# Batch-norm matmul: weight load moved to fp32 HWDGE staging with on-chip bf16 casts, and the opening matmul schedule reordered

A Trainium2 kernel in Tile, reviewed for correctness before it was run.

## The reference

~~~python
import numpy as np
def setup_inputs():
    batch, m, k, n = 16, 512, 1024, 768
    return {
        "x": np.random.randn(batch, m, k).astype(np.float32),
        "weight": np.random.randn(k, n).astype(np.float32),
        "gamma": np.ones(n, dtype=np.float32),
        "beta": np.zeros(n, dtype=np.float32),
        "eps": np.float32(1e-5),
    }
def reference(x: np.ndarray, weight: np.ndarray, gamma: np.ndarray,
              beta: np.ndarray, eps: float) -> np.ndarray:
    y = np.matmul(x, weight)
    mean = np.mean(y, axis=(0, 1), keepdims=True)
    var = np.var(y, axis=(0, 1), keepdims=True)
    y_norm = (y - mean) / np.sqrt(var + eps)
    return (gamma * y_norm + beta).astype(np.float32)
import numpy as _np_drawn
_drawn = setup_inputs
def setup_inputs():
    _np_drawn.random.seed(243028848)
    return _drawn()
~~~

## The kernel before

This version passed the check below.

~~~python
from contextlib import ExitStack
import concourse.bass as bass
import concourse.tile as tile
from concourse import bass_utils, mybir
from concourse.masks import make_identity
from concourse._compat import with_exitstack
@with_exitstack
def kernel_body(
    ctx: ExitStack,
    tc: tile.TileContext,
    x: bass.AP,
    weight: bass.AP,
    gamma: bass.AP,
    beta: bass.AP,
    eps: float,
    out: bass.AP,
):
    nc = tc.nc
    f32 = mybir.dt.float32
    bf16 = mybir.dt.bfloat16
    AF = mybir.ActivationFunctionType
    ALU = mybir.AluOpType
    B, M0, K = x.shape
    Kw, N = weight.shape
    assert K == Kw
    M = B * M0
    P = 128
    NT = N // P
    KQ = K // 4
    CH = 512
    RT = CH // P
    C = M // CH
    QR = 256
    QPC = CH // QR
    JW = KQ // 64
    WAKE = 30
    FILL = 8
    EARLY = 5
    SHORT = 2
    GA = 3
    COLS = (0, 5, 10, 15)
    NA = GA * P
    PAD = 29
    WIDE = 7
    HELD = 1
    GY = 3
    x_flat = x.flatten_outer_dims()
    out_flat = out.flatten_outer_dims()
    singles = ctx.enter_context(tc.tile_pool(name="singles", bufs=1))
    xtpool = ctx.enter_context(tc.tile_pool(name="xtpool", bufs=C - EARLY))
    ypool = ctx.enter_context(tc.tile_pool(name="ypool", bufs=C + (NT - GA) * 2 + 1))
    sqpool = ctx.enter_context(tc.tile_pool(name="sqpool", bufs=4))
    psum = ctx.enter_context(tc.tile_pool(name="psum", bufs=8, space=bass.MemoryType.PSUM))
    last = {}
    def seq(bi):
        ins = bi.ins
        prev = last.get(ins.engine)
        if prev is not None:
            tc.add_manual_dep(
                ins, prev,
                mybir.DependencyInfo(mybir.DependencyClass.NoSync, mybir.DependencyReason.DATA),
                reason="order",
            )
        last[ins.engine] = ins.name
        return bi
    RING = 3 * CH // 32 * KQ // 2
    gamma_sb = singles.tile([P, NT], f32)
    beta_sb = singles.tile([P, NT], f32)
    scale = singles.tile([P, NT], f32)
    shift = singles.tile([P, NT], f32)
    ident = singles.tile([P, P], bf16)
    ring = singles.tile([P, RING], f32)
    w_sb = singles.tile([P, JW, 2, N], bf16)
    eps_sb = singles.tile([P, 1], f32)
    seq(nc.vector.memset(eps_sb, float(eps)))
    idle_sb = sqpool.tile([P, CH], bf16, tag="sq")
    seq(nc.vector.memset(idle_sb, 0.0))
    ones = singles.tile([P, P], f32)
    seq(nc.vector.memset(ones, 1.0 / M))
    full = singles.tile([P, P], f32)
    seq(nc.vector.memset(full, 1.0))
    sum1 = singles.tile([P, NA], f32)
    sum2 = singles.tile([P, NA], f32)
    sum3 = singles.tile([P, NA], f32)
    for acc in (sum1, sum2, sum3):
        seq(nc.vector.memset(acc, 0.0))
    stats = singles.tile([P, GA * len(COLS) + (NT - GA) * C + PAD, 6], f32)
    ngamma = singles.tile([P, NT], f32)
    nscale = singles.tile([P, 1], f32)
    fin = singles.tile([P, 21], f32)
    msq = singles.tile([P, GA], f32)
    mv = singles.tile([P, NT, 2], f32)
    std = singles.tile([P, NT], f32)
    tmp = singles.tile([P, NT], f32)
    rstd = singles.tile([P, 1], f32)
    warm = singles.tile([P, 1], f32)
    seq(nc.scalar.activation(warm, eps_sb, AF.Sqrt))
    xs, xT, py, ygrp, yrow, ops, ost, aff = {}, {}, {}, {}, {}, {}, {}, {}
    turns = []
    head = [0]
    def piece(words):
        if head[0] + words > RING:
            head[0] = 0
        head[0] += words
        return ring[:, head[0] - words:head[0]]
    def load_affine():
        seq(nc.vector.memset(gamma_sb, 0.0))
        seq(nc.vector.memset(beta_sb, 0.0))
        for nt in range(NT):
            seq(nc.sync.dma_start(gamma_sb[:, nt:nt + 1], gamma[nt * P:(nt + 1) * P, None]))
            seq(nc.sync.dma_start(beta_sb[:, nt:nt + 1], beta[nt * P:(nt + 1) * P, None]))
    def load_w(jw, jw1):
        rows = weight.rearrange("(i jw c e) n -> i c jw (e n)", i=4, jw=JW, e=2)
        dst = w_sb.rearrange("p jw e n -> p jw (e n)")
        for i in range(4):
            seq(nc.gpsimd.dma_start(dst[32 * i:32 * i + 32, jw:jw1], rows[i, :, jw:jw1]))
    def wake(count):
        idle_ps = psum.tile([P, CH], f32, tag="b")
        for _ in range(count):
            seq(nc.tensor.matmul(idle_ps, idle_sb[:, 0:P], idle_sb, start=True, stop=True))
    def load_x(m0, rows):
        x_bf = piece(rows // 32 * KQ // 2).bitcast(bf16).rearrange("p (t k) -> p t k", k=KQ)
        xs[m0] = x_bf
        src = x_flat[m0:m0 + rows].rearrange("(t r) k -> r t k", r=32)
        for i in range(4):
            seq(nc.gpsimd.dma_start(x_bf[32 * i:32 * i + 32], src[:, :, KQ * i:KQ * (i + 1)]))
    def turn_x(m0, t0, jw0=0, jw1=JW):
        c, half = divmod((m0 + 32 * t0) // QR, QPC)
        if c not in xT:
            xT_sb = xtpool.tile([P, JW, CH, 2], bf16, tag="xT")
            xT[c] = xT_sb
        src = xs[m0][:, t0:t0 + QR // 32].rearrange("p t k -> p (t k)").bitcast(f32)
        src = src.rearrange("p (t jw c) -> p t jw c", jw=JW, c=32)
        dst = xT[c].rearrange("p jw m e -> p (jw m e)").bitcast(f32)
        dst = dst.rearrange("p (jw q t r) -> p q t jw r", jw=JW, q=QPC, r=32)
        seq(nc.vector.transpose(dst[:, half, :, jw0:jw1], src[:, :, jw0:jw1]))
    def bank(key):
        if key not in py:
            y_ps = psum.tile([P, CH], f32, tag="b")
            py[key] = y_ps
        return py[key]
    def mm_rows(c, s, jws=range(JW)):
        y_ps = bank(("row", c, s))[:, 0:NA]
        for jw in jws:
            for e in range(2):
                seq(nc.tensor.matmul(
                    y_ps, xT[c][:, jw, s * P:(s + 1) * P, e], w_sb[:, jw, e, 0:NA],
                    start=(jw == 0 and e == 0), stop=(jw == JW - 1 and e == 1),
                    skip_group_check=True,
                ))
    def mm(nt, c, jws=range(JW), q0=0, q1=QPC):
        y_ps = bank((nt, c))[:, q0 * QR:q1 * QR]
        for jw in jws:
            for e in range(2):
                seq(nc.tensor.matmul(
                    y_ps, w_sb[:, jw, e, nt * P:(nt + 1) * P], xT[c][:, jw, q0 * QR:q1 * QR, e],
                    start=(jw == 0 and e == 0 and q0 == 0), stop=(jw == JW - 1 and e == 1),
                    skip_group_check=True,
                ))
                if turns:
                    turn_one()
    def square(c, s):
        sq_sb = sqpool.tile([P, NA], f32, tag="sq")
        py["sq", c, s] = sq_sb
        seq(nc.scalar.activation(sq_sb, py["row", c, s][:, 0:NA], AF.Square))
    def add_squares(c, s):
        eng, acc = (nc.vector, sum3) if s == RT - 1 and c < C - 3 else (nc.gpsimd, sum2)
        seq(eng.tensor_add(acc, acc, py.pop(("sq", c, s))))
    def add_rows(c, s):
        seq(nc.vector.tensor_add(sum1, py["row", c, s][:, 0:NA], sum1))
    def keep_rows(c, s):
        if c not in yrow:
            y_sb = ypool.tile([P, RT, NA], bf16, tag="y")
            yrow[c] = y_sb
        seq(nc.scalar.copy(yrow[c][:, s], py.pop(("row", c, s))[:, 0:NA]))
    def merge_rows():
        seq(nc.gpsimd.tensor_add(sum2, sum2, sum3))
    def sums_rows():
        tot_ps = psum.tile([P, CH], f32, tag="b")
        aff["tot"] = tot_ps
        for i, acc in enumerate((sum1, sum2)):
            for a in range(GA):
                seq(nc.tensor.matmul(
                    tot_ps[:, i * GA + a:i * GA + a + 1], acc[:, a * P:(a + 1) * P], ones[:, 0:1],
                    start=True, stop=True, skip_group_check=True,
                ))
    def affine_rows():
        g = slice(0, GA)
        mean, var = mv[:, g, 0], mv[:, g, 1]
        share = len(COLS) / C
        for nt in range(GA):
            seq(nc.vector.bn_aggr(mv[:, nt, :], stats_of(nt)))
        seq(nc.vector.tensor_mul(msq, mean, mean))
        seq(nc.vector.tensor_add(var, var, msq))
        seq(nc.vector.scalar_tensor_tensor(
            mean, mean, share, aff["tot"][:, 0:GA], op0=ALU.mult, op1=ALU.add))
        seq(nc.vector.tensor_mul(msq, mean, mean))
        seq(nc.vector.scalar_tensor_tensor(
            var, var, share, aff["tot"][:, GA:2 * GA], op0=ALU.mult, op1=ALU.add))
        seq(nc.vector.tensor_sub(var, var, msq))
        seq(nc.vector.tensor_scalar(var, var, 0.0, None, op0=ALU.max))
        seq(nc.scalar.activation(std[:, g], var, AF.Sqrt, bias=eps_sb, scale=1.0))
        seq(nc.vector.tensor_mul(tmp[:, g], mean, gamma_sb[:, g]))
        seq(nc.vector.reciprocal(std[:, g], std[:, g]))
        seq(nc.vector.tensor_mul(scale[:, g], std[:, g], gamma_sb[:, g]))
        diag = piece(2 * NA).rearrange("p (i a n) -> p i a n", i=2, n=P)
        aff["diag"] = diag
        for a in range(GA):
            seq(nc.vector.tensor_scalar(diag[:, 0, a], ident, scale[:, a:a + 1], None, op0=ALU.mult))
        seq(nc.vector.tensor_mul(tmp[:, g], tmp[:, g], std[:, g]))
        seq(nc.vector.tensor_sub(shift[:, g], beta_sb[:, g], tmp[:, g]))
    def shift_diag():
        for a in range(GA):
            seq(nc.vector.tensor_scalar(
                aff["diag"][:, 1, a], ident, shift[:, a:a + 1], None, op0=ALU.mult))
    def spread_rows(i):
        a_ps = psum.tile([P, CH], f32, tag="b")
        aff[i] = a_ps[:, 0:NA]
        seq(nc.tensor.matmul(aff[i], full, aff["diag"][:, i], start=True, stop=True))
        if i == 1:
            seq(nc.scalar.copy(sum1, aff[i]))
    def norm_rows(c, s):
        if c >= WIDE and s:
            o_sb = ypool.tile([P, 2, NA], f32, tag="y")
        else:
            o_sb = piece(2 * NA).rearrange("p (s n) -> p s n", n=NA)
        ost["row", c, s] = o_sb
        seq(nc.vector.tensor_mul(
            o_sb, yrow[c][:, s:s + 2], aff[0][:, None, :].to_broadcast([P, 2, NA]),
        ))
    def shift_rows(c, s):
        o_sb = ost["row", c, s]
        seq(nc.gpsimd.tensor_add(o_sb, o_sb, sum1[:, None, :].to_broadcast([P, 2, NA])))
    def store_rows(c, s):
        m0 = c * CH + s * P
        seq(nc.sync.dma_start(
            out_flat[m0:m0 + 2 * P, 0:NA].rearrange("(s p) n -> p s n", p=P),
            ost.pop(("row", c, s)),
        ))
    def y(nt, c):
        key, i = ((nt, c // GY), c % GY) if nt >= GA else ((0, c), nt)
        if key not in ygrp:
            y_sb = ypool.tile([P, GY, CH], bf16, tag="y")
            ygrp[key] = y_sb
        return ygrp[key][:, i]
    def stats_of(nt):
        if nt < GA:
            return stats[:, nt * len(COLS):(nt + 1) * len(COLS)]
        return stats[:, GA * len(COLS) + (nt - GA) * C:GA * len(COLS) + (nt - GA + 1) * C]
    def bn(nt, c):
        if (nt, c) == (NT - 1, C - 2):
            seq(nc.vector.bn_stats(fin[:, 3:9], py[nt, c]))
            return
        i = c if nt >= GA else COLS.index(c)
        seq(nc.vector.bn_stats(stats_of(nt)[:, i, :], py[nt, c]))
    def sum_up():
        seq(nc.vector.memset(fin[:, 0:1], float((C - 2) * CH)))
        seq(nc.vector.bn_aggr(fin[:, 1:3], stats_of(NT - 1)[:, 0:C - 2]))
        seq(nc.vector.tensor_scalar(
            fin[:, 2:3], fin[:, 2:3], float((C - 2) * CH), None, op0=ALU.mult))
    def mm_half(q):
        y_ps = psum.tile([P, CH], f32, tag="b")
        py["half", q] = y_ps[:, 0:QR]
        for jw in range(JW):
            for e in range(2):
                seq(nc.tensor.matmul(
                    y_ps[:, 0:QR], w_sb[:, jw, e, (NT - 1) * P:NT * P],
                    xT[C - 1][:, jw, q * QR:(q + 1) * QR, e],
                    start=(jw == 0 and e == 0), stop=(jw == JW - 1 and e == 1),
                ))
    def bn_half(q):
        seq(nc.vector.bn_stats(fin[:, 9 + 6 * q:15 + 6 * q], py["half", q]))
    def keep_half(q):
        seq(nc.scalar.copy(y(NT - 1, C - 1)[:, q * QR:(q + 1) * QR], py.pop(("half", q))))
    def keep(nt, c):
        seq(nc.scalar.copy(y(nt, c), py.pop((nt, c))))
    def negate_gamma():
        seq(nc.vector.tensor_scalar(ngamma, gamma_sb, -1.0, None, op0=ALU.mult))
    def finish_var(nt):
        one = slice(nt, nt + 1)
        seq(nc.vector.bn_aggr(mv[:, nt, :], stats_of(nt)))
        seq(nc.scalar.activation(std[:, one], mv[:, nt, 1:2], AF.Sqrt, bias=eps_sb, scale=1.0))
        seq(nc.vector.reciprocal(rstd, std[:, one]))
    def finish_affine(nt):
        one = slice(nt, nt + 1)
        seq(nc.scalar.activation(nscale, rstd, AF.Identity, scale=ngamma[:, one]))
        seq(nc.scalar.activation(scale[:, one], rstd, AF.Identity, scale=gamma_sb[:, one]))
        seq(nc.scalar.activation(
            shift[:, one], mv[:, nt, 0:1], AF.Identity, bias=beta_sb[:, one], scale=nscale))
    def finish(nt):
        one = slice(nt, nt + 1)
        src = stats_of(nt) if nt < NT - 1 else fin
        seq(nc.vector.bn_aggr(mv[:, nt, :], src))
        seq(nc.scalar.activation(std[:, one], mv[:, nt, 1:2], AF.Sqrt, bias=eps_sb, scale=1.0))
        seq(nc.vector.scalar_tensor_tensor(
            tmp[:, one], mv[:, nt, 0:1], -1.0, gamma_sb[:, one], op0=ALU.mult, op1=ALU.mult,
        ))
        seq(nc.vector.reciprocal(rstd, std[:, one]))
        seq(nc.vector.tensor_mul(scale[:, one], rstd, gamma_sb[:, one]))
        seq(nc.vector.scalar_tensor_tensor(
            shift[:, one], tmp[:, one], rstd, beta_sb[:, one], op0=ALU.mult, op1=ALU.add,
        ))
    def norm(nt, c, eng):
        if eng == "act":
            seq(nc.scalar.activation(
                y(nt, c), y(nt, c), AF.Identity,
                bias=shift[:, nt:nt + 1], scale=scale[:, nt:nt + 1],
            ))
        else:
            seq((nc.vector if eng == "dve" else nc.gpsimd).tensor_scalar(
                y(nt, c), y(nt, c), scale[:, nt:nt + 1], shift[:, nt:nt + 1],
                op0=ALU.mult, op1=ALU.add,
            ))
    def turn_y(nts, m0, tiles):
        o_ps = psum.tile([P, tiles, len(nts), P], bf16, tag="b")
        ops[nts, m0] = o_ps
        for s in range(tiles):
            c, i = divmod(m0 // P + s, RT)
            for a, nt in enumerate(nts):
                turns.append(((nts, m0), o_ps[:, s, a], y(nt, c)[:, i * P:(i + 1) * P]))
    def turn_one():
        _, dst, src = turns.pop(0)
        seq(nc.tensor.transpose(dst, src, ident))
    def out_copy(nts, m0, eng, late=False):
        while any(k == (nts, m0) for k, _, _ in turns):
            turn_one()
        src = ops.pop((nts, m0)).rearrange("p s a n -> p s (a n)")
        tiles, cols = src.shape[1:]
        if late:
            o_sb = xtpool.tile([P, tiles, cols], f32, tag="xT")
        else:
            o_sb = piece(tiles * cols).rearrange("p (s n) -> p s n", n=cols)
        ost[nts, m0] = o_sb
        if eng == "act":
            seq(nc.scalar.copy(o_sb, src))
        else:
            seq(nc.vector.tensor_copy(o_sb, src))
    def store(nts, m0, tiles):
        seq(nc.sync.dma_start(
            out_flat[m0:m0 + tiles * P, nts[0] * P:(nts[-1] + 1) * P].rearrange(
                "(s p) n -> p s n", p=P),
            ost.pop((nts, m0)),
        ))
    events = []
    def at(t, fn, *args):
        events.append((t, len(events), fn, args))
    Q_US, MM_US, ROW_US = 2.7, 1.75, 1.31
    t = 1.0
    arrive = {}
    order = [("x", 0), ("w", 0, 1), ("x", 1), ("w", 1, 2), ("w", 2, 4)]
    order += [("x", q) for q in range(2, SHORT * QPC)] + [("c", c) for c in range(SHORT, C)]
    for kind, n, *n1 in order:
        if kind == "w":
            at(t, load_w, n, *n1)
            t += 2.1 * (n1[0] - n)
            arrive["w", n] = t + 3.5
            if n1[0] == JW:
                at(t, make_identity, nc, ident)
            continue
        rows = QR if kind == "x" else CH
        m0 = n * rows
        if m0 == M // 2:
            at(t, load_affine)
        at(t if n < SHORT + 2 else t - 2.0, load_x, m0, rows)
        t += Q_US * rows / QR
        for i in range(rows // QR):
            tx = t + 3.2 + 1.3 * i
            if m0 < CH:
                at(tx, turn_x, m0, 0, 0, JW // 2)
                at(tx + 0.1, turn_x, m0, 0, JW // 2, JW)
            else:
                at(tx, turn_x, m0, i * QR // 32)
            for s in range(QR // P):
                arrive[(m0 + i * QR) // P + s] = tx + 1.3
    at(1.0, wake, WAKE)
    pe = 0.0
    def rows_unit(c, s, jws=range(JW), span=ROW_US):
        nonlocal pe
        pe = max(pe, arrive[c * RT + s])
        at(pe, mm_rows, c, s, jws)
        pe += span
        if jws[-1] == JW - 1:
            at(pe + 0.2, square, c, s)
            at(pe + 0.7, add_rows, c, s)
            at(pe + 0.9, add_squares, c, s)
            at(pe + 1.6, keep_rows, c, s)
    def unit(nt, c, span, jws=range(JW)):
        nonlocal pe
        pe = max(pe, arrive[c * RT + RT - 1])
        at(pe, mm, nt, c, jws)
        pe += span
        if jws[-1] == JW - 1:
            at(pe + 0.2, bn, nt, c)
            at(pe + 1.0, keep, nt, c)
    def part(w, q0, q1, jws):
        nonlocal pe
        pe = max(pe, arrive["w", w], arrive[q1 * QR // P - 1])
        for nt in range(NT):
            at(pe, mm, nt, 0, jws, q0, q1)
            pe += MM_US * len(jws) / JW * (q1 - q0) / QPC
    part(0, 0, 1, [0])
    at(pe, wake, FILL)
    part(0, 1, 2, [0])
    part(1, 0, 2, [1])
    pe = max(pe, arrive["w", 2])
    for nt in range(NT):
        unit(nt, 0, MM_US / 2, [2, 3])
    for c in range(1, C):
        if c in COLS:
            for nt in range(GA):
                unit(nt, c, MM_US)
                if c == C - 1 and nt == 1:
                    at(pe, sums_rows)
        else:
            for s in range(RT):
                rows_unit(c, s)
        if c < EARLY:
            for nt in range(GA, NT):
                unit(nt, c, MM_US)
        if c == C - 3:
            at(pe + 2.0, merge_rows)
    S = pe
    at(S - 30.0, negate_gamma)
    at(S + 0.9, affine_rows)
    at(S + 2.4, shift_diag)
    at(S + 4.4, spread_rows, 0)
    at(S + 5.6, spread_rows, 1)
    for nt in range(GA):
        at(S + 5.0, norm, nt, 0, "dve")
    ga = tuple(range(GA))
    tr, tk = S + 4.7, S + 6.3
    for c in range(C):
        if c in COLS:
            for nt in range(GA):
                if c:
                    at(tk - 3.4 + 0.8 * nt, norm, nt, c, "act")
            for s in range(0, RT, 2):
                at(tk + 0.7 * s, turn_y, ga, c * CH + s * P, 2)
                at(tk + 0.7 * s + 1.9, out_copy, ga, c * CH + s * P, "act")
                at(tk + 0.7 * s + 2.7, store, ga, c * CH + s * P, 2)
            tk += 9.6 if c else 7.2
        else:
            for s in range(0, RT, 2):
                at(tr, norm_rows, c, s)
                at(tr + 1.1, shift_rows, c, s)
                at(tr + 3.0, store_rows, c, s)
                tr += 1.85
    def outputs(nt, t0, step):
        for b in range(C // 2):
            tb = t0 + step * b
            if nt == NT - 2 and b >= C // 2 - HELD:
                held.append(b)
                continue
            for i in range(2):
                at(tb - 2.2 + 0.5 * i, norm, nt, 2 * b + i, "act" if tb < tr + 2.0 and i == 0 else "dve")
            at(tb, turn_y, (nt,), 2 * b * CH, 2 * RT)
            at(tb + 2.2, out_copy, (nt,), 2 * b * CH, "act")
            at(tb + 2.3, store, (nt,), 2 * b * CH, 2 * RT)
    def held_outputs(nt, t0):
        for i, b in enumerate(held):
            for j in range(2):
                at(t0 - 3.0 + 0.4 * (2 * i + j), norm, nt, 2 * b + j, "dve")
            at(t0 + 0.05, turn_y, (nt,), 2 * b * CH, 2 * RT)
            at(t0 + 0.7 + 0.1 * i, out_copy, (nt,), 2 * b * CH, "act")
            at(t0 + 0.75 + 0.1 * i, store, (nt,), 2 * b * CH, 2 * RT)
    def last_outputs(nt, t0):
        for c in range(C):
            tb = t0 + 0.6 * c
            at(tb - 1.2, norm, nt, c, "dve")
            at(tb, turn_y, (nt,), c * CH, RT)
            at(tb + 0.5, out_copy, (nt,), c * CH, "act", True)
            at(tb + 0.6, store, (nt,), c * CH, RT)
    held = []
    halves = [range(JW // 2), range(JW // 2, JW)]
    for nt in range(GA, NT):
        for c in range(EARLY, C):
            if (nt, c) == (NT - 1, C - 1):
                for q in range(QPC):
                    at(pe, mm_half, q)
                    pe += 0.9
                    at(pe + 0.2, bn_half, q)
                    at(pe + (0.4 if q == 0 else 1.0), keep_half, q)
                at(pe - 2.4, sum_up)
                continue
            for jws in halves:
                unit(nt, c, MM_US / 2 + (0.12 if nt == GA else 0.17), jws)
        if nt < NT - 1:
            at(pe + 0.55, finish_var, nt)
            at(pe + 1.6, finish_affine, nt)
        else:
            at(pe + 0.55, finish, nt)
        if nt == GA:
            outputs(nt, S + 37.0, 2.3)
        elif nt < NT - 1:
            outputs(nt, pe + 4.6, 1.85)
        else:
            held_outputs(nt - 1, pe)
            last_outputs(nt, pe + 3.0)
    events.sort(key=lambda e: e[:2])
    for _, _, fn, args in events:
        fn(*args)
_INS = ['x', 'weight', 'gamma', 'beta', 'eps']
_OUTS = [((16, 512, 768), 'float32')]
_NUMBERS = {'eps': 9.999999747378752e-06}
def kernel(**inputs):
    import numpy as _np
    import concourse.bacc as _bacc
    import concourse.tile as _tile
    from concourse import mybir as _mybir
    from concourse.bass_utils import run_bass_kernel_spmd as _run
    nc = _bacc.Bacc("TRN2", target_bir_lowering=False, num_devices=1)
    arrays, args = {}, []
    for name in _INS:
        if name in _NUMBERS:
            args.append(_NUMBERS[name])
            continue
        a = _np.ascontiguousarray(inputs[name])
        if a.dtype.kind in "iu":
            a = a.astype(_np.int64)
        arrays[f"in_{name}_dram"] = a
        args.append(nc.dram_tensor(f"in_{name}_dram", a.shape, _mybir.dt.from_np(a.dtype), kind="ExternalInput").ap())
    for i, (shape, dtype) in enumerate(_OUTS):
        dt = _mybir.dt.from_np(_np.dtype(dtype))
        args.append(nc.dram_tensor(f"out_{i}_dram", shape, dt, kind="ExternalOutput").ap())
    with _tile.TileContext(nc) as tc:
        kernel_body(tc, *args)
    r = _run(nc, [arrays], core_ids=[0])
    got = tuple(r.results[0][f"out_{i}_dram"] for i in range(len(_OUTS)))
    return got[0]
~~~

## The change

The weight no longer goes through casting DMAs on the GpSimd queue, where it competed with the loads of `x`. Four fp32 slabs arrive on the sync queue into tiles borrowed from the `xT` slots. ScalarE and VectorE cast them to bf16 in `w_sb`, and a small GpSimd copy of slab `GATE` holds the later `x` loads back until that slab has landed. The opening matmuls now run three weight slabs on the first half of chunk 0, then the same three on the second half, and finish with the last slab over the whole chunk.

~~~diff
--- before.py
+++ after.py
@@ -33,9 +33,10 @@
     QR = 256
     QPC = CH // QR
     JW = KQ // 64
     WAKE = 30
-    FILL = 8
+    FILL = 4
+    GATE = 2
     EARLY = 5
     SHORT = 2
     GA = 3
     COLS = (0, 5, 10, 15)
@@ -94,9 +95,9 @@
     tmp = singles.tile([P, NT], f32)
     rstd = singles.tile([P, 1], f32)
     warm = singles.tile([P, 1], f32)
     seq(nc.scalar.activation(warm, eps_sb, AF.Sqrt))
-    xs, xT, py, ygrp, yrow, ops, ost, aff = {}, {}, {}, {}, {}, {}, {}, {}
+    ws, xs, xT, py, ygrp, yrow, ops, ost, aff = {}, {}, {}, {}, {}, {}, {}, {}, {}
     turns = []
     head = [0]
     def piece(words):
         if head[0] + words > RING:
@@ -108,13 +109,23 @@
         seq(nc.vector.memset(beta_sb, 0.0))
         for nt in range(NT):
             seq(nc.sync.dma_start(gamma_sb[:, nt:nt + 1], gamma[nt * P:(nt + 1) * P, None]))
             seq(nc.sync.dma_start(beta_sb[:, nt:nt + 1], beta[nt * P:(nt + 1) * P, None]))
-    def load_w(jw, jw1):
-        rows = weight.rearrange("(i jw c e) n -> i c jw (e n)", i=4, jw=JW, e=2)
-        dst = w_sb.rearrange("p jw e n -> p jw (e n)")
+    def load_w(jw):
+        w_f = xtpool.tile([P, 4, NA + 16], f32, tag="xT")
+        ws[jw] = w_f
+        rows = weight.rearrange("(i jw c e) (h n) -> i jw c (e h) n", i=4, jw=JW, e=2, h=2)
         for i in range(4):
-            seq(nc.gpsimd.dma_start(dst[32 * i:32 * i + 32, jw:jw1], rows[i, :, jw:jw1]))
+            seq(nc.sync.dma_start(w_f[32 * i:32 * i + 32, :, 0:NA], rows[i, jw]))
+    def cast_w(jw):
+        dst = w_sb[:, jw].rearrange("p e (h n) -> p (e h) n", h=2)
+        seq(nc.scalar.copy(dst[:, 0:2], ws[jw][:, 0:2, 0:NA]))
+        if jw == GATE:
+            seq(nc.gpsimd.tensor_copy(dst[:, 3, NA - 32:NA], ws[jw][:, 3, NA - 32:NA]))
+            seq(nc.vector.tensor_copy(dst[:, 2], ws[jw][:, 2, 0:NA]))
+            seq(nc.vector.tensor_copy(dst[:, 3, 0:NA - 32], ws[jw][:, 3, 0:NA - 32]))
+        else:
+            seq(nc.vector.tensor_copy(dst[:, 2:4], ws[jw][:, 2:4, 0:NA]))
     def wake(count):
         idle_ps = psum.tile([P, CH], f32, tag="b")
         for _ in range(count):
             seq(nc.tensor.matmul(idle_ps, idle_sb[:, 0:P], idle_sb, start=True, stop=True))
@@ -346,26 +357,25 @@
         events.append((t, len(events), fn, args))
     Q_US, MM_US, ROW_US = 2.7, 1.75, 1.31
     t = 1.0
     arrive = {}
-    order = [("x", 0), ("w", 0, 1), ("x", 1), ("w", 1, 2), ("w", 2, 4)]
-    order += [("x", q) for q in range(2, SHORT * QPC)] + [("c", c) for c in range(SHORT, C)]
-    for kind, n, *n1 in order:
-        if kind == "w":
-            at(t, load_w, n, *n1)
-            t += 2.1 * (n1[0] - n)
-            arrive["w", n] = t + 3.5
-            if n1[0] == JW:
-                at(t, make_identity, nc, ident)
-            continue
+    WCAST = (7.5, 10.5, 14.0, 17.5)
+    for jw in range(JW):
+        at(0.5, load_w, jw)
+        at(WCAST[jw], cast_w, jw)
+    at(13.0, make_identity, nc, ident)
+    order = [("x", q) for q in range(SHORT * QPC)] + [("c", c) for c in range(SHORT, C)]
+    for kind, n in order:
+        if (kind, n) == ("x", 2):
+            t = 14.1
         rows = QR if kind == "x" else CH
         m0 = n * rows
         if m0 == M // 2:
             at(t, load_affine)
         at(t if n < SHORT + 2 else t - 2.0, load_x, m0, rows)
         t += Q_US * rows / QR
         for i in range(rows // QR):
-            tx = t + 3.2 + 1.3 * i
+            tx = {0: 9.6, QR: 15.3}.get(m0, t + 3.2 + 1.3 * i)
             if m0 < CH:
                 at(tx, turn_x, m0, 0, 0, JW // 2)
                 at(tx + 0.1, turn_x, m0, 0, JW // 2, JW)
             else:
@@ -391,21 +401,22 @@
         pe += span
         if jws[-1] == JW - 1:
             at(pe + 0.2, bn, nt, c)
             at(pe + 1.0, keep, nt, c)
-    def part(w, q0, q1, jws):
+    def part(q0, q1, jws):
         nonlocal pe
-        pe = max(pe, arrive["w", w], arrive[q1 * QR // P - 1])
+        pe = max(pe, arrive[q1 * QR // P - 1], WCAST[jws[0]] + 0.8)
         for nt in range(NT):
             at(pe, mm, nt, 0, jws, q0, q1)
             pe += MM_US * len(jws) / JW * (q1 - q0) / QPC
-    part(0, 0, 1, [0])
+    for jw in range(JW - 1):
+        part(0, 1, [jw])
     at(pe, wake, FILL)
-    part(0, 1, 2, [0])
-    part(1, 0, 2, [1])
-    pe = max(pe, arrive["w", 2])
+    for jw in range(JW - 1):
+        part(1, 2, [jw])
+    pe = max(pe, WCAST[JW - 1] + 0.8)
     for nt in range(NT):
-        unit(nt, 0, MM_US / 2, [2, 3])
+        unit(nt, 0, MM_US / 4, [JW - 1])
     for c in range(1, C):
         if c in COLS:
             for nt in range(GA):
                 unit(nt, c, MM_US)
~~~

## The check

The check is the build for the chip, then a run in the instruction-level simulator with its race detector on. The run must end, and the outputs must be finite and agree with the reference within bounds. The ways it can end:

A. it passes
B. a data race: two accesses to the same memory (SBUF, PSUM or DRAM) that nothing orders, a PSUM bank conflict among them
C. a semaphore race: a wait that different increments can meet, or an increment or clear that is not ordered with a wait and can change what the wait sees
D. deadlock or hang: instructions wait on each other for ever, whether the build finds the cycle, the simulator stops, or the run times out
E. NaN or inf turns up in an output or on the way
F. wrong values: finite, but they differ from the reference by more than the check allows
G. a read of memory that was never written or still holds another tile's data, or an access out of bounds
H. the build refuses the kernel: no space, an operand or instruction that the hardware rules do not allow, or a check of the builder such as low-precision accumulation
I. the chip stops the program with an error

## The review, before the run

**Staging slots.** This place deserves the least trust, because `w_f` shares tag `"xT"` with tiles that fill the pool later.
- The pool has `C - EARLY` = 11 slots of 4·512·2·2 = 8192 B. A `w_f` takes 4·400·4 = 6400 B, so the slot size does not grow.
- First-write order is w0..w3, then xT0..xT15. Tiles xT0..xT6 fill the other seven slots.
- xT7 needs one staging slot back. The casts stand at 7.5 to 17.5 in the event list, and the first `turn_x` of chunk 7 stands at about 55.
- xT11..xT15 need xT0..xT4. Those chunks finish all six column tiles by about 65, while xT11 is first written at about 77.
- Chunks 5..15 then hold exactly 11 slots, as before. No cycle over slots appears.

**Program order of writes and reads.** Tile's dependencies follow the sorted event list, so each producer must sort first.
- Weight: casts at 7.5, 10.5, 14.0 and 17.5. First uses are at 10.9, 12.2, 14.8 and 20.5, enforced by `WCAST[jws[0]] + 0.8` and `WCAST[JW - 1] + 0.8`.
- Chunk 0: `turn_x` at 9.6/9.7 and 15.3/15.4. First uses are at 10.9 and 16.6.
- Chunk 1: turns at 20.0 and 22.7. Its rows begin at about 23.2, and rows 2 and 3 come after `arrive` = 24.0.
- `load_w` at 0.5 precedes every cast.

**Weight layout.**
- `"(i jw c e) (h n) -> i jw c (e h) n"` keeps axis order. Strides 768 and 384 merge, so `rows[i, jw]` is [32, 4, 384] and matches `w_f[32*i:32*i+32, :, 0:NA]`.
- `"p e (h n) -> p (e h) n"` on `w_sb[:, jw]` merges the same way, so slab index 2e+h agrees on both sides.
- Every slab is fully covered. ScalarE writes 0:2. VectorE writes 2:4, or for slab 2 it writes 2 and 3[0:352] while GpSimd writes 3[352:384].
- The writes are disjoint. The 16 pad columns are never read, so no NaN enters.

**PSUM.** For bank `(nt, 0)`, `start` is true once, at jw 0, e 0, q0 0.
- The Trainium skill's page on PSUM says that such a matmul clears the written-bits of the whole 2 KiB bank over the quadrants it writes. The first `q0 = 1` matmul therefore overwrites columns 256:512, and later ones accumulate.
- Three slabs on half 0, three on half 1, then jw 3 over both halves gives eight contributions per column. No second start reaches the bank.
- Banks: first `wake`, six accumulators and second `wake` make 8 of 8. `mm_rows(1, 0)` and `mm_rows(1, 1)` can reuse the wake banks. `mm_rows(1, 2)` at 25.8 needs `(0, 0)`, whose `bn` and `keep` stand at 21.2 and 22.0.

**Engine-order cycles.**
- GpSimd runs x0, x1, the gate copy, then x2 onwards. The gate waits only for the slab 2 DMAs, which take free slots on the sync queue.
- ScalarE's casts precede every `keep`. VectorE's casts wait only on weight DMAs.
- `make_identity` stays outside `seq`, as before, and its users come much later.
- From x2 on the `x` load events move by -0.7, and from chunk 1 on the tensor-engine events move by about -0.4. Work after `S` keeps its relative order.

**Ring.** The sequence of `piece` calls is unchanged: x0, x1, x2, x3, c2 and so on. c3 reuses words 0:2048 after the chunk 0 transposes.

**Semaphores and races.** All waits are generated by Tile. Sixteen sync DMAs exceed the eight hardware DMA lanes, but the old opening already queued 20 GpSimd DMAs back to back, and `load_affine` issues twelve on sync. All `w_sb` and `w_f` accesses go through tracked tiles. The release of a `w_f` covers its readers before a transpose writes the slot.

**Build rules.** The fp32-to-bf16 copies are SBUF to SBUF, with equal shapes and element-aligned starts. The sync DMAs do not cast, so HWDGE accepts them.

**Numerics.** Operands are still bf16 with fp32 accumulation. The order of additions to each column of chunk 0 is not touched, and the statistics code is the same.

A 93%, B 1%, C 1%, D 2%, E 0.5%, F 1%, G 0.5%, H 1%, I 0%.
Forecast: A.

## The result

The version passed the check. It also gave the right result on a Trainium2 chip.

## An earlier try

An earlier version of this change read memory that it had not written, or went out of bounds:

~~~text
RuntimeError: Attempt to read data for sbuf tensor w_sb_76 (id: 12) accessed memory that's uninitialized
~~~

From that version to this one:

~~~diff
--- before.py
+++ after.py
@@ -358,9 +358,10 @@
     Q_US, MM_US, ROW_US = 2.7, 1.75, 1.31
     t = 1.0
     arrive = {}
+    WCAST = (7.5, 10.5, 14.0, 17.5)
     for jw in range(JW):
         at(0.5, load_w, jw)
-        at((7.5, 10.5, 14.0, 17.5)[jw], cast_w, jw)
+        at(WCAST[jw], cast_w, jw)
     at(13.0, make_identity, nc, ident)
     order = [("x", q) for q in range(SHORT * QPC)] + [("c", c) for c in range(SHORT, C)]
     for kind, n in order:
@@ -403,7 +404,7 @@
             at(pe + 1.0, keep, nt, c)
     def part(q0, q1, jws):
         nonlocal pe
-        pe = max(pe, arrive[q1 * QR // P - 1])
+        pe = max(pe, arrive[q1 * QR // P - 1], WCAST[jws[0]] + 0.8)
         for nt in range(NT):
             at(pe, mm, nt, 0, jws, q0, q1)
             pe += MM_US * len(jws) / JW * (q1 - q0) / QPC
@@ -412,6 +413,7 @@
     at(pe, wake, FILL)
     for jw in range(JW - 1):
         part(1, 2, [jw])
+    pe = max(pe, WCAST[JW - 1] + 0.8)
     for nt in range(NT):
         unit(nt, 0, MM_US / 4, [JW - 1])
     for c in range(1, C):
~~~

## Why

The program is traced in the order left by `events.sort(key=lambda e: e[:2])`. Tile orders a read after a write only if the write stands earlier in that order, so the hand-set times decide correctness here as well as speed.

**Slab casts before their matmuls.** This is the place the earlier try decides.
- `cast_w` stands at 7.5, 10.5, 14.0 and 17.5. The first `turn_x` is at 9.6, so `arrive[1]` is 10.9.
- One `part` on a half chunk lasts 6 · 1.75 / 4 / 2 = 1.3125. Without a bound, slabs 0, 1 and 2 begin at 10.9, 12.21 and 13.525.
- In the earlier try the slab 2 matmuls for `nt` 0, 1 and 2 sort at 13.525, 13.744 and 13.963, before the cast at 14.0. They were traced as reads of bytes with no writer yet, so the cast could only be ordered after them. The simulator stopped on `w_sb_76`.
- Now `WCAST[jws[0]] + 0.8` lifts that part to 14.8.
- The same bound does nothing for slab 0 (8.3 against 10.9) or slab 1 (11.3 against 12.21). `pe = max(pe, WCAST[JW - 1] + 0.8)` gives 18.3, while `pe` is already 20.54. Only slab 2 needed the repair.

**Full cover of `w_sb`.** In the `GATE` slab, `dst[:, 3]` is split at `NA - 32` between VectorE and GpSimd. Index 3 is e = 1, h = 1, so the GpSimd share is weight columns 736:768 of the odd rows. Dropping that copy without widening VectorE's would leave bytes unwritten that the last column tile reads (not run).

**Borrowed slots.** The tag `"xT"` has 11 slots of 8192 B, and a `w_f` takes 6400 B.
- Four staging tiles and xT0 to xT6 can fill the pool, so xT7 to xT10 may have to wait for the slots freed by the casts.
- The last cast is at 17.5, and the first transpose of chunk 7 is at 55.1.
- xT11 to xT15 take the slots of chunks 0 to 4, whose six column tiles end near 65. The first transpose of chunk 11 is at 76.7.
- Had all four casts been traced after chunk 7's transposes on VectorE, they could have closed a wait cycle (not run).

**One start per bank.** `start=(jw == 0 and e == 0 and q0 == 0)` is true once per `(nt, 0)`. The Trainium skill's PSUM page says that such a matmul clears the written-bits of the whole bank over the quadrants it writes, and leaves the data it does not write. Half 1 therefore overwrites with its first matmul and adds afterwards. A second start at `q0 = 1` would clear half 0's bits after three slabs, and slab 3 would overwrite that partial sum instead of adding to it (not run).

**The gate and the x loads.** GpSimd runs the gate copy at 14.0, and `load_x` for quarter 2 follows at 14.1, in the order that `seq` fixes. The copy waits only for slab 2's sync DMAs, which write free slots, so what it waits for does not wait on GpSimd.

**Not settled.** The error text names `w_sb` but no slab; slab 2 follows from the arithmetic. No run shows whether the gate is needed, nor what the change does to the run time.

## On a chip

This version also gave the right result on a Trainium2 chip. The Trainium skill's DMA page reports stale reads on trn2 in one test program when two DMAs in flight shared a semaphore.

## The review in hindsight

The forecast was right. The step that decided it is "First uses are at 10.9, 12.2, 14.8 and 20.5, enforced by `WCAST[jws[0]] + 0.8` and `WCAST[JW - 1] + 0.8`." It set every slab's cast against its first matmul in the sorted list, which is the order the earlier try got wrong.

One flaw is real. The review called the staging slots the place that "deserves the least trust", though their margins are wide: a cast at 17.5 against a transpose at 55. It also did not say that the bound binds for slab 2 alone. Working out the times without the bound gives 13.525 against 14.0, a gap of half a unit, and points to the program order as the fragile place.

## What to carry to other kernels

Where a Tile kernel traces its instructions in the order of hand-set times, list for each region of a buffer, and for each refill of it, the time of its writes and of the first read of them, and require the writes to sort first. When a producer moves, as from a DMA to a cast with its own times, tie each consumer's time to the producer's constant instead of relying on consumer pacing. Here, without the bound, three of four slabs cleared by 1.7 units or more and one missed by half a unit, so check every trip and not just the first.
